# A change to a kernel

A Trainium2 kernel in raw Bass. Each change is traced through the code before it is run; then its result is given, and at the end why.

## The inputs

From the reference program:

~~~python
D_MODEL = 2048
BATCH = 1
SEQ = 256
DEPTH = 1
D_SSD = 2048
SSD_HEAD_DIM = 64
SSD_HEADS = D_SSD // SSD_HEAD_DIM
SSD_GROUPS = 4
SSD_STATE = 128
CONV_K = 5
CONV_CH = D_SSD + 2 * SSD_GROUPS * SSD_STATE
CHUNK = 128
ATT_HEADS = 16
ATT_HEAD_DIM = 64
ATT_V_DIM = 2 * ATT_HEAD_DIM
Q_COLS = 2 * ATT_HEADS * ATT_HEAD_DIM
V_COLS = ATT_HEADS * ATT_V_DIM
Q_BLOCK = 128
ROPE_THETA = 10000.0
N_BRANCHES = 2
IN_SPLITS = (D_SSD, CONV_CH, 2 * SSD_HEADS, Q_COLS, Q_COLS, V_COLS, N_BRANCHES * D_MODEL)
IN_COLS = sum(IN_SPLITS)
SPLIT_POINTS = [int(s) for s in np.cumsum(IN_SPLITS)[:-1]]
PEER_HEADS = 8
PEER_NKEYS = 128
PEER_EXPERTS = PEER_NKEYS * PEER_NKEYS
PEER_KEY_DIM = 256
PEER_HALF = PEER_KEY_DIM // 2
PEER_TOPK = 16
TOK_BLOCK = 128
PLE_DIM = 256
EPS = 1e-6
kernel_name = 'hybrid_ssd_diffattn_peer_block'
~~~

The reference program's inputs, by name, type and shape:

~~~text
x: float32 [1, 256, 2048]
p: float32 [1, 1, 256, 256]
positions: int32 [1, 256]
norm1_g: float32 [1, 2048]
w_in: float32 [1, 2048, 15424]
conv_w: float32 [1, 5, 3072]
conv_b: float32 [1, 3072]
a_log_f: float32 [1, 32]
a_log_b: float32 [1, 32]
dt_bias_f: float32 [1, 32]
dt_bias_b: float32 [1, 32]
d_skip: float32 [1, 32]
ssd_norm_g: float32 [1, 2048]
q_norm_g: float32 [1, 64]
k_norm_g: float32 [1, 64]
lam_q1: float32 [1, 64]
lam_k1: float32 [1, 64]
lam_q2: float32 [1, 64]
lam_k2: float32 [1, 64]
subln_g: float32 [1, 128]
w_ssd_br: float32 [1, 2048, 2048]
w_att_br: float32 [1, 2048, 2048]
w_out: float32 [1, 2048, 2048]
norm2_g: float32 [1, 2048]
peer_wq: float32 [1, 2048, 2048]
peer_keys: float32 [1, 8, 2, 128, 128]
peer_u: float32 [1, 16384, 2048]
peer_v: float32 [1, 16384, 2048]
norm3_g: float32 [1, 2048]
ple_gate_w: float32 [1, 2048, 2048]
ple_up_w: float32 [1, 256, 2048]
~~~

## The kernel

This version passes the check below. Parts that the changes do not touch are left out, as marked.

~~~python
from contextlib import ExitStack
import concourse.bass as bass
import numpy as np
from concourse import mybir
F32 = mybir.dt.float32
F32R = mybir.dt.float32r
I32 = mybir.dt.int32
U32 = mybir.dt.uint32
ALU = mybir.AluOpType
ACT = mybir.ActivationFunctionType
AX = mybir.AxisListType
P = 128
D = 2048
TT = 2
S = TT * P
KC = D // P
SSD_HEADS, SSD_DIM, GROUPS, STATE = 32, 64, 4, 128
HPG = SSD_HEADS // GROUPS
CONV_K = 5
XBC = (D + 2 * GROUPS * STATE) // P
ATT_HEADS, ATT_DIM = 16, 64
EXPERT_HEADS, NKEYS, TOPK = 8, 128, 16
PICKS = EXPERT_HEADS * TOPK
PLE = 256
EPS = 1e-6
LAM_INIT = 0.2
SCALE = ATT_DIM ** -0.5
LOWEST = -3.0e38
SLOTS = 8
NB = 512
PIECE = 2 * NB
RING = 4
AHEAD = 2
STAGES = [("xbc", 6), ("q", 4), ("k", 4), ("v", 4), ("z", 4), ("gates", 8),
          ("ssd_out", 4), ("att_out", 4), ("w_out", 4), ("peer_q", 4), ("ple_gate", 4)]
FIRST = {}
_n = 0
for _name, _k in STAGES:
    FIRST[_name] = _n
    _n += _k
BLOCKS = _n
PIECES = 8 * BLOCKS
XT_0 = 57
SSD_0, SSD_STEP = 62, 10
NORM_0, NORM_STEP = 82, 4
ATT_0, ATT_STEP = 150, 4
O_NORM = 219
Y_NORM = 179
X_NORM = 339
KEYS_0 = 350
TURNS = {1: FIRST["ssd_out"], 2: FIRST["att_out"], 3: FIRST["w_out"], 4: FIRST["peer_q"]}
G1, GS, G2, G3, GA, CW = 0, 16, 32, 48, 64, 65
CB = CW + XBC * CONV_K
COLS = CB + XBC
R_DTB, R_ALOG, R_DSKIP, R_QG, R_KG, R_LAM, R_INV = 0, 64, 128, 160, 224, 288, 544
ROWS = 576
class Steps:
    def __init__(self, eng, sem):
        self.eng, self.sem, self.n = eng, sem, 0
    def mark(self, ins):
        ins.then_inc(self.sem, 1)
        self.n = self.n + 1
    def wait(self):
        self.eng.wait_ge(self.sem, self.n)
def turn_step(s, late):
    for k, first in TURNS.items():
        m = s - late - 8 * first
        if -8 <= m < -2:
            return k, m + 8
        if 2 <= m < 4:
            return k, m + 4
    return None
def build(nc, x, wall, wdt_in, cols, rows, pos, g2, keys_t, peer_u, peer_v, p_t, ple_up, out):
    ctx = ExitStack()
    with ctx:
        def sb(name, shape, dt=F32):
            return ctx.enter_context(nc.sbuf_tensor(name, shape, dt))
        def sem(name):
            return ctx.enter_context(nc.semaphore(name))
# ... lines 80 to 98 left out
        def carve(at, *shapes):
            views = []
            for shape in shapes:
                n = int(np.prod(shape))
                v = small[:, at:at + n]
                if len(shape) > 1:
                    names = "abcd"[:len(shape)]
                    v = v.rearrange("p (" + " ".join(names) + ") -> p " + " ".join(names),
                                    **dict(zip(names, shape)))
                views.append(v)
                at += n
            return views
# ... lines 111 to 117 left out
        v16, i16, i16f, sc16, ps16, psf, ef, esum, picks, gate, dots = carve(
            0, (KC, TOPK), (KC, TOPK), (KC, TOPK), (EXPERT_HEADS, TOPK), (EXPERT_HEADS, TOPK),
            (2, PICKS), (2, PICKS), (2, EXPERT_HEADS), (TT, PICKS), (TT, PICKS), (TT, PICKS))
        i16, ps16, picks = i16.bitcast(U32), ps16.bitcast(U32), picks.bitcast(I32)
        PS = ctx.enter_context(nc.psum_tensor("PS", [P, 8 * NB], F32))
        def blk(first, n=1):
            return work[:, first * D:(first + n) * D]
        def bank(b, n=1):
            return PS[:, b * NB:(b + n) * NB]
        def tiles(v):
            return v.rearrange("p (t d) -> p t d", t=TT)
        def by_block(v):
            return v.rearrange("p (b t n) -> p b t n", t=TT, n=NB)
# ... lines 131 to 136 left out
        used = sem("used")
        banks_free = sem("banks_free")
        own_act = sem("own_act")
# ... lines 140 to 148 left out
        turned_lo = sem("turned_lo")
# ... lines 150 to 205 left out
        h2_ready = sem("h2_ready")
# ... lines 207 to 213 left out
        row_in = [sem(f"row_in{k}") for k in range(SLOTS)]
        row_free = sem("row_free")
# ... lines 216 to 218 left out
        ple_out = sem("ple_out")
# ... lines 220 to 247 left out
        h2 = tiles(blk(8, 2))
# ... lines 249 to 255 left out
        slot = blk(0, SLOTS).rearrange("p (n d) -> p n d", n=SLOTS)
# ... lines 257 to 259 left out
        JUNK = [7, 3, 0, 0]
        def head_src(n):
            return qkv[:, 4 * (n // 8) + (n % 8) // 2, n % 2, :]
        def head_cols(w, t, h):
            return qkv[:, 4 * w + h // 4, t, (h % 4) * P:(h % 4 + 1) * P]
        def gates_of(b):
            return mixed[:, b] if b < 4 else g_att[:, b - 4]
        def ssd_step(s):
            return (s - SSD_0) // SSD_STEP, (s - SSD_0) % SSD_STEP
        def att_step(s):
            return (s - ATT_0) // ATT_STEP, (s - ATT_0) % ATT_STEP
        def norm_step(s):
            return (s - NORM_0) // NORM_STEP, (s - NORM_0) % NORM_STEP
        def read_out(s, j=1):
            if s % 8 != j or s < 8:
                return None, 0, 0
            n = s // 8 - 1
            name = [m for m, k in STAGES if FIRST[m] <= n][-1]
            return name, n - FIRST[name], n % 2
        block = ctx.enter_context(nc.Block())
        @block.sync
        def _(sp):
# ... lines 282 to 285 left out
            with sp.Fori(1, PIECES // RING) as g:
                for k in range(RING):
                    sp.wait_ge(lo_split, RING * g - RING + k + 1)
                    sp.dma_start(w_raw[:, k, :], wall[bass.ds(RING * g + k, 1)]
                                 .rearrange("o p n -> (o p) n")).then_inc(raw_in[k], 16)
            with sp.Fori(0, D // NB) as b:
                sp.wait_ge(out_ready, b + 1)
                sp.dma_start(out[:, :, bass.ds(b * NB, NB)].rearrange("t p n -> p t n"),
                             x1[:, :, bass.ds(b * NB, NB)]).then_inc(stored, 16)
            sp.wait_ge(stored, 16 * (D // NB))
        @block.gpsimd
        def _(pool):
# ... lines 298 to 313 left out
            def heads(v):
                return v.rearrange("p (h d) -> p h d", h=HPG)
            def per_head(v, n):
                return v.unsqueeze(2).to_broadcast([P, HPG, n])
# ... lines 318 to 321 left out
                def steps_of_a(r, m):
                    if n:
                        pool.wait_ge(seg_sum, 2 * n - 1 + r)
                    pool.tensor_tensor(rh[:, r], m[:, :].unsqueeze(1).to_broadcast([P, HPG, P]),
                                       per_head(av[:, c, 32 * r + g * HPG:32 * r + (g + 1) * HPG], P),
                                       ALU.mult).then_inc(rh_ready, 1)
# ... lines 328 to 352 left out
            for t in range(TT):
                pool.wait_ge(x_scaled, t + 1)
                pool.tensor_tensor(h2[:, t, :], h2[:, t, :], g2_sb, ALU.mult).then_inc(h2_ready, 1)
            done = 0
            for t in range(TT):
                for table in (peer_u, peer_v):
                    with pool.Fori(0, PICKS // (2 * SLOTS)) as i:
                        for half in range(2):
                            first = done + half * SLOTS + 2 * SLOTS * i
                            pool.wait_ge(row_free, first + 1)
                            if table is peer_u and half == 0:
                                pool.wait_ge(picked, EXPERT_HEADS * t + i + 1)
# ... lines 365 to 368 left out
                            for s in range(SLOTS):
                                pool.wait_ge(row_free, first + s + 1)
                                if done == 0 and half == 0 and s == 5:
                                    pool.wait_ge(h2_ready, TT)
                                if done == 0 and half == 0 and s == 6:
                                    pool.wait_ge(key_sum, 4)
                                pool.sem_inc(gathers_due, 1)
                                k = half * SLOTS + s
                                pool.indirect_dma_start(
                                    slot[:, s, :], None, table[:, :],
                                    bass.IndirectOffsetOnAxis(ap=staged[:, k:k + 1], axis=0),
                                ).then_inc(row_in[s], 16)
                    done += PICKS
                    if done == 2 * PICKS:
# ... lines 383 to 386 left out
        def _(act):
            act.sem_inc(used, RING)
            act.sem_inc(banks_free, 4)
            act.dma_start(colc[:, :], cols).then_inc(small_in, 16)
            act.dma_start(rowc[:, :], rows[0:1, :].to_broadcast([P, ROWS])).then_inc(small_in, 16)
            act.dma_start(pos_i[:, :], pos).then_inc(small_in, 16)
            act.dma_start(wdt, wdt_in).then_inc(small_in, 16)
            def hi(n):
                act.wait_ge(raw_in[n % RING], 16 * (n // RING + 1))
                act.wait_ge(used, n + 1)
                if n == RING - 1:
                    act.wait_ge(dt_sum, 1)
                act.activation(w_hi[:, n % RING, :], w_raw[:, n % RING, :], ACT.Copy).then_inc(hi_split, 1)
            def square(k, t, src):
                if t:
                    act.wait_ge(own_act, k + 1)
                ins = act.activation(bank(0, 4) if (k, t) == (3, 0) else blk(JUNK[k]), src[:, t, :],
                                     ACT.Square, accum_out=stat[:, k, 0, t:t + 1])
                ins.then_inc(squares if t else own_act, 1)
            def root(k):
                act.wait_ge(means, k + 1)
                act.activation(stat[:, k, 2, :], stat[:, k, 1, :], ACT.Sqrt).then_inc(roots, 1)
            def gain(k, c):
                at = GA if k == 2 else {0: G1, 1: GS, 4: G2, 5: G3}[k] + c
                return colc[:, at:at + 1]
            def turn(k, m):
                act.wait_ge(turned, 8 * k + m + 1)
                if k == 3:
                    act.activation(act_hi[:, 2 * m:2 * m + 2, :],
                                   bank(4 + m % 4).rearrange("p (c s) -> p c s", c=2), ACT.Copy)\
                        .then_inc(turned_hi, 1)
                    return
                for c in range(2):
                    ins = act.activation(act_hi[:, 2 * m + c, :], bank(4 + m % 4)[:, c * S:(c + 1) * S],
                                         ACT.Copy, scale=gain(k, 2 * m + c))
                ins.then_inc(turned_hi, 1)
            def xbc_rows(b, parity):
                act.wait_ge(pad_zero, 2)
                for m in range(2):
                    act.activation(pad[:, 4 * parity + 2 * m:4 * parity + 2 * m + 2, 2:2 + S],
                                   bank(2 * parity + m).rearrange("p (m s) -> p m s", m=2),
                                   ACT.Copy).then_inc(banks_free, 1)
# ... lines 429 to 510 left out
            def beside(s):
                if s < 56:
                    beside_xbc(s)
                elif s < ATT_0 - 2:
                    beside_ssd(s)
                elif s < 232:
                    beside_att(s)
                name, b, parity = read_out(s)
                out_banks = [bank(2 * parity + t) for t in range(TT)]
                if name == "xbc":
                    xbc_rows(b, parity)
                if name in ("q", "k", "v"):
                    for t in range(TT):
                        act.activation(qkv[:, 4 * ("q", "k", "v").index(name) + b, t, :], out_banks[t],
                                       ACT.Copy).then_inc(banks_free, 1)
                if name == "z":
                    if b == 0:
                        act.wait_ge(roped, 16)
                    if b >= 2:
                        act.wait_ge(y_gated, b - 1)
                    for t in range(TT):
                        act.activation(z_tmp[:, parity, t, :], out_banks[t], ACT.Silu).then_inc(banks_free, 1)
                if name == "gates":
                    if b == 0:
                        act.wait_ge(y_done, 8)
                    if b == 4:
                        act.wait_ge(qk_turned, ATT_HEADS)
                    for t in range(TT):
                        act.activation(gates_of(b)[:, t, :], out_banks[t], ACT.Sigmoid).then_inc(banks_free, 1)
                due = turn_step(s, 2)
                if due:
                    turn(*due)
                if s in (X_NORM, X_NORM + 2):
                    act.wait_ge(banks_free, 4 + 2 * FIRST["peer_q"])
                    square(2, (s - X_NORM) // 2, x1)
                if s == X_NORM + 6:
                    root(2)
                if s in (X_NORM + 11, X_NORM + 13):
                    t = (s - X_NORM - 11) // 2
                    act.wait_ge(inverses, 3)
                    act.wait_ge(turned_lo, 32)
                    act.activation(h2[:, t, :], x1[:, t, :], ACT.Copy, scale=stat[:, 2, 3, t:t + 1])\
                        .then_inc(x_scaled, 1)
                if name == "peer_q":
                    pq_rows(b, parity)
                name, b, parity = read_out(s, 5)
                if name == "peer_q":
                    key_rows(b)
            def key_rows(b):
                act.wait_ge(key_sum, b + 1)
                if b == 0:
                    act.wait_ge(inverses, 3)
                if b >= 2:
                    act.wait_ge(picked, 2 * b - 2)
                for t, dst in ((0, scores_0[:, b % 2]), (1, scores_1[:, b])):
                    act.activation(dst, bank(4 + 2 * (b % 2) + t).rearrange("p (n k) -> p n k", n=4),
                                   ACT.Copy, scale=stat[:, 2, 3, t:t + 1]).then_inc(key_out, 1)
            def pq_rows(b, parity):
                if b == 0:
                    act.wait_ge(head_ms, 18)
                if b >= 2:
                    act.wait_ge(key_sum, b - 1)
                for m in range(2):
                    act.activation(pq[:, b % 2, 2 * m:2 * m + 2, :],
                                   bank(2 * parity + m).rearrange("p (m s) -> p m s", m=2), ACT.Copy)\
                        .then_inc(banks_free, 1)
            for n in range(AHEAD):
                hi(n)
            act.wait_ge(x_in[0], 16)
            square(0, 0, x_sb)
            act.wait_ge(small_in, 64)
            act.activation(w_hi[:, RING - 1, :], wdt, ACT.Copy).then_inc(dt_hi, 1)
            root(0)
            for m in range(8):
                turn(0, m)
            for s in range(8 * FIRST["ple_gate"]):
                hi(s + AHEAD)
                beside(s)
            act.wait_ge(used, RING + 8 * FIRST["ple_gate"])
            pq_rows(3, 1)
            key_rows(3)
            def turn5(t):
                for m in range(4):
                    act.wait_ge(turned, 40 + 4 * t + m + 1)
                    for c in range(4):
                        ins = act.activation(act_hi[:, 4 * m + c, t * P:(t + 1) * P],
                                             bank(4 + m)[:, c * P:(c + 1) * P], ACT.Copy,
                                             scale=gain(5, 4 * m + c))
                    ins.then_inc(turned_hi, 1)
            for t in range(TT):
                act.wait_ge(top_sub, (t + 1) * EXPERT_HEADS)
                act.activation(gate[:, t, :], gate[:, t, :], ACT.Exp).then_inc(top_exp, 1)
                act.wait_ge(row_free, SLOTS + (2 * t + 1) * PICKS)
                act.activation(dots[:, t, :], dots[:, t, :], ACT.Gelu).then_inc(gelued, 1)
                if t == 0:
                    act.wait_ge(row_free, SLOTS + 2 * PICKS)
                    turn5(0)
                    for b in range(D // NB):
                        act.wait_ge(ple_sum, b + 1)
                        act.activation(up_sb[:, b], tiles(bank(2 * (b % 2), 2)), ACT.Copy).then_inc(ple_out, 1)
                    act.wait_ge(ple_out, 4)
                    square(3, 0, x1)
            act.wait_ge(row_free, SLOTS + 4 * PICKS)
            turn5(1)
            square(3, 1, x1)
            for s in range(8 * FIRST["ple_gate"], PIECES + 8):
                if s + AHEAD < PIECES:
                    hi(s + AHEAD)
                if s == 8 * FIRST["ple_gate"] + 3:
                    root(3)
                name, b, parity = read_out(s, 1)
                if name == "ple_gate":
                    act.wait_ge(used, RING + 8 * (s // 8))
                    if b == 0:
                        act.wait_ge(inverses, 4)
                    if b >= 2:
# ... lines 627 to 631 left out
        def _(dve):
            own = Steps(dve, own_dve)
            dve.sem_inc(row_free, SLOTS)
            def step(ins):
                own.mark(ins)
                own.wait()
            def lo(n):
                dve.wait_ge(hi_split, n + 1)
                dve.tensor_tensor(w_lo[:, n % RING, :], w_raw[:, n % RING, :],
                                  w_hi[:, n % RING, :].bitcast(F32), ALU.subtract).then_inc(lo_split, 1)
            def mean(k):
                if k == 0:
                    dve.wait_ge(own_act, 1)
                else:
                    dve.wait_ge(squares, k)
                dve.tensor_scalar(stat[:, k, 1, :], stat[:, k, 0, :], 1.0 / D, EPS, ALU.mult, ALU.add)\
                    .then_inc(means, 1)
            def inverse(k):
                dve.wait_ge(roots, k + 1)
                dve.reciprocal(stat[:, k, 3, :], stat[:, k, 2, :]).then_inc(inverses, 1)
                dve.wait_ge(inverses, k + 1)
            def gain(k, c):
                at = GA if k == 2 else {0: G1, 1: GS, 4: G2, 5: G3}[k] + c
                return colc[:, at:at + 1]
            def turn(k, m):
                dve.wait_ge(turned_hi, 8 * k + m + 1)
                if k == 3:
                    dve.tensor_tensor(act_lo[:, 2 * m:2 * m + 2, :],
                                      bank(4 + m % 4).rearrange("p (c s) -> p c s", c=2),
                                      act_hi[:, 2 * m:2 * m + 2, :].bitcast(F32), ALU.subtract)\
                        .then_inc(turned_lo, 1)
                    return
                for c in range(2):
                    ins = dve.scalar_tensor_tensor(
                        out=act_lo[:, 2 * m + c, :], in0=bank(4 + m % 4)[:, c * S:(c + 1) * S],
                        scalar=gain(k, 2 * m + c), in1=act_hi[:, 2 * m + c, :].bitcast(F32),
                        op0=ALU.mult, op1=ALU.subtract)
                ins.then_inc(turned_lo, 1)
            def dt_before():
                dve.wait_ge(dt_turned, 1)
                step(dve.tensor_tensor(dtt[:, 0, :].rearrange("p (t h) -> p t h", t=TT),
                                       bank(5)[:, 0:TT * 64].rearrange("p (t h) -> p t h", t=TT),
                                       rowc[:, R_DTB:R_DTB + 64].unsqueeze(1).to_broadcast([P, TT, 64]),
                                       ALU.add))
                dve.scalar_tensor_tensor(out=dtt[:, 1, :], in0=dtt[:, 0, :], scalar=-1.0, in1=dtt[:, 0, :],
                                         op0=ALU.mult, op1=ALU.max).then_inc(dt_abs, 1)
# ... lines 678 to 696 left out
            def rotary_angles(k):
                C1, C2 = 6.28125, 0.0019350051879882812
                C3 = 6.283185307179586 - C1 - C2
                MAGIC, PI = 1.5 * 2.0 ** 23, 3.1415925
# ... lines 701 to 720 left out
            def lambda_sums():
                step(dve.tensor_tensor(lamp, rowc[:, R_LAM:R_LAM + 128].rearrange("p (k d) -> p k d", k=2),
                                       rowc[:, R_LAM + 128:R_LAM + 256].rearrange("p (k d) -> p k d", k=2),
                                       ALU.mult))
                dve.tensor_reduce(lam[:, 0:2], lamp, AX.X, ALU.add).then_inc(lam_sum, 1)
# ... lines 726 to 781 left out
            def heads(v):
                return v.rearrange("p (h d) -> p h d", h=HPG)
            def per_head(v):
                return v.unsqueeze(2).to_broadcast([P, HPG, SSD_DIM])
            def outputs(n):
                g, c = n // TT, n % TT
                dve.wait_ge(y_sum, n + 1)
                step(dve.tensor_tensor(heads(ytmp), heads(bank(7)), per_head(ex[:, c, g * HPG:(g + 1) * HPG]),
                                       ALU.mult))
                step(dve.tensor_tensor(ytmp, ytmp, bank(6), ALU.add))
                dve.wait_ge(skip_ready, n + 1)
                dve.tensor_tensor(xt[:, c, g * NB:(g + 1) * NB], ytmp, xsk, ALU.add).then_inc(y_done, 1)
            def decayed_cb(n, r):
                dve.wait_ge(seg_exp, 2 * n + r + 1)
                dve.tensor_tensor(em[:, r], em[:, r], cbm[:, r, :].unsqueeze(1).to_broadcast([P, HPG, P]),
                                  ALU.mult).then_inc(em_ready, 1)
            def eight(v):
                return v.rearrange("p (h d) -> p h d", h=8)
            def head_norm(n):
                dve.wait_ge(head_sq, n + 1)
                step(dve.tensor_reduce(hstat[:, 0, 0:8], eight(sq), AX.X, ALU.add))
                dve.tensor_scalar(hstat[:, 1, 0:8], hstat[:, 0, 0:8], 1.0 / ATT_DIM, EPS,
                                  ALU.mult, ALU.add).then_inc(head_ms, 1)
# ... lines 805 to 843 left out
            def maxima(h):
                dve.wait_ge(scored, h + 1)
                for j in range(2):
                    own.mark(dve.tensor_reduce(mx[:, h % 2, 2 * j:2 * j + 2], tiles(bank(5 + j)), AX.X,
                                               ALU.max))
                own.wait()
                if h >= 2:
                    dve.wait_ge(expd, h - 1)
                dve.tensor_scalar(nmx[:, h % 2, :], mx[:, h % 2, :], -SCALE, None, ALU.mult).then_inc(maxed, 1)
            def combine(h):
                dve.wait_ge(expd, h + 1)
# ... lines 855 to 907 left out
            def beside(s):
                if s < 56:
                    beside_xbc(s)
                elif s < ATT_0 - 2:
                    beside_ssd(s)
                elif s < 232:
                    beside_att(s)
                name, b, parity = read_out(s, 2)
                if name == "z":
                    dve.wait_ge(banks_free, 4 + 2 * (FIRST["z"] + b + 1))
                    y = xt[:, :, b * NB:(b + 1) * NB]
                    dve.tensor_tensor(y, y, z_tmp[:, parity], ALU.mult).then_inc(y_gated, 1)
                name, b, parity = read_out(s)
                out_banks = [bank(2 * parity + t) for t in range(TT)]
                if name in ("ssd_out", "att_out", "w_out"):
                    dve.wait_ge(used, RING + 8 * (s // 8))
                if name == "ssd_out":
                    for t in range(TT):
                        dve.scalar_tensor_tensor(out=mixed[:, b, t, :], in0=out_banks[t],
                                                 scalar=stat[:, 1, 3, t:t + 1], in1=mixed[:, b, t, :],
                                                 op0=ALU.mult, op1=ALU.mult).then_inc(banks_free, 1)
                if name == "att_out":
                    for t in range(TT):
                        dve.tensor_tensor(g_att[:, b, t, :], g_att[:, b, t, :], out_banks[t], ALU.mult)\
                            .then_inc(banks_free, 1)
                    dve.wait_ge(banks_free, 4 + 2 * (FIRST["att_out"] + b + 1))
                    dve.tensor_tensor(mixed[:, b], mixed[:, b], g_att[:, b], ALU.add).then_inc(mixed_ready, 1)
                if name == "w_out":
                    if b == 0:
                        dve.wait_ge(x_again, 32)
                    for t in range(TT):
                        xb = x1[:, t, b * NB:(b + 1) * NB]
                        dve.tensor_tensor(xb, xb, out_banks[t], ALU.add).then_inc(banks_free, 1)
                due = turn_step(s, 2)
                if due:
                    turn(*due)
                if s == X_NORM + 4:
                    mean(2)
                if s == X_NORM + 8:
                    inverse(2)
                b, at = (s - KEYS_0) // 8, (s - KEYS_0) % 8
                if b == 0 and at == 0:
                    step(dve.tensor_copy(iota_f[:, :], iota_i[:, :]))
                if b == 0:
                    key_steps(b, at)
            def top16(rows):
                for r in range(2):
                    eight_at = slice(8 * r, 8 * r + 8)
                    for src, vals, idx in rows:
                        own.mark(dve.max(vals[:, eight_at], src))
                    own.wait()
                    for src, vals, idx in rows:
                        own.mark(dve.max_index(idx[:, eight_at], vals[:, eight_at], src))
                    own.wait()
                    if r == 0:
                        for src, vals, idx in rows:
                            own.mark(dve.match_replace(src, vals[:, 0:8], src, LOWEST))
                        own.wait()
            def best_keys(t, h):
                dve.wait_ge(key_out, 2 * (h // 2) + t + 1)
                src = (scores_0[:, (h // 2) % 2], scores_1[:, h // 2])[t]
                top16([(src[:, 2 * (h % 2) + k, :], v16[:, 2 * h + k, :], i16[:, 2 * h + k, :])
                       for k in range(2)])
            def best_sums(t, h):
                a0, a1 = v16[:, 2 * h, :], v16[:, 2 * h + 1, :]
                step(dve.tensor_tensor(cand.rearrange("p (a b) -> p a b", a=TOPK),
                                       a0.unsqueeze(2).to_broadcast([P, TOPK, TOPK]),
                                       a1.unsqueeze(1).to_broadcast([P, TOPK, TOPK]), ALU.add))
                top16([(cand, sc16[:, h, :], ps16[:, h, :])])
                dve.tensor_scalar(gate[:, t, h * TOPK:(h + 1) * TOPK], sc16[:, h, :], sc16[:, h, 0:1], None,
                                  ALU.subtract).then_inc(top_sub, 1)
            def experts(t, h):
                n = 2 * TOPK
                at = slice(h * TOPK, h * TOPK + n)
                pk = picks[:, t, at]
                pos16 = ps16.rearrange("p h k -> p (h k)")[:, at].bitcast(I32)
                step(dve.tensor_copy(i16f[:, 2 * h:2 * h + 4, :], i16[:, 2 * h:2 * h + 4, :]))
                for k in range(2):
                    if k == 0:
                        step(dve.tensor_scalar(pk, pos16, 4, None, ALU.logical_shift_right))
                    else:
                        step(dve.tensor_scalar(pk, pos16, TOPK - 1, None, ALU.bitwise_and))
                    step(dve.tensor_copy(psf[:, k, at], pk))
                    step(dve.tensor_tensor(onehot, psf[:, k, at].unsqueeze(2).to_broadcast([P, n, TOPK]),
                                           iota_f[:, :].unsqueeze(1).to_broadcast([P, n, TOPK]), ALU.is_equal))
                    oh = onehot.rearrange("p (h k) c -> p h k c", h=2)
                    ii = i16f.rearrange("p (h k) c -> p h k c", k=2)[:, h:h + 2, k, :]
                    step(dve.tensor_tensor(oh, oh, ii.unsqueeze(2).to_broadcast([P, 2, TOPK, TOPK]), ALU.mult))
                    step(dve.tensor_reduce(ef[:, k, at], onehot, AX.X, ALU.add))
                step(dve.scalar_tensor_tensor(out=psf[:, 0, at], in0=ef[:, 0, at], scalar=float(NKEYS),
                                              in1=ef[:, 1, at], op0=ALU.mult, op1=ALU.add))
                dve.tensor_copy(pk, psf[:, 0, at]).then_inc(picked, 2)
            def softmax(t):
                dve.wait_ge(top_exp, t + 1)
                g3 = gate[:, t, :].rearrange("p (h k) -> p h k", h=EXPERT_HEADS)
                step(dve.tensor_reduce(esum[:, 0, :], g3, AX.X, ALU.add))
                step(dve.reciprocal(esum[:, 1, :], esum[:, 0, :]))
                step(dve.tensor_tensor(g3, g3, esum[:, 1, :].unsqueeze(2).to_broadcast([P, EXPERT_HEADS, TOPK]),
                                       ALU.mult))
            def key_steps(b, at):
                if at in (1, 3):
                    best_keys(0, 2 * b + at // 2)
                if at in (2, 4):
                    best_sums(0, 2 * b + at // 2 - 1)
                if at == 5:
                    experts(0, 2 * b)
            def between_rows(n):
                rest = [(b, at) for b in range(1, 4) for at in range(1, 6)]
                if n < len(rest):
                    key_steps(*rest[n])
                    return
                h, at = 2 * ((n - len(rest)) // 5), (n - len(rest)) % 5
                if h >= EXPERT_HEADS:
                    return
                if at in (0, 2):
                    best_keys(1, h + at // 2)
                if at in (1, 3):
                    best_sums(1, h + at // 2)
                if at == 4:
                    experts(1, h)
            for b in range(2):
                dve.memset(pad[:, 4 * b:4 * b + 4, :], 0.0).then_inc(pad_zero, 1)
            for n in range(AHEAD):
                lo(n)
            dve.wait_ge(dt_hi, 1)
            dve.tensor_tensor(w_lo[:, RING - 1, :], wdt, w_hi[:, RING - 1, :].bitcast(F32), ALU.subtract)\
                .then_inc(dt_lo, 1)
            dve.wait_ge(x_in[1], 16)
            step(dve.scalar_tensor_tensor(out=blk(6), in0=x_sb[:, 1, :], scalar=1.0, in1=x_sb[:, 1, :],
                                          op0=ALU.mult, op1=ALU.mult, accum_out=stat[:, 0, 0, 1:2]))
            mean(0)
            inverse(0)
            for t in range(TT):
                ins = dve.tensor_scalar(x_sb[:, t, :], x_sb[:, t, :], stat[:, 0, 3, t:t + 1], None, ALU.mult)
            ins.then_inc(h_ready, 1)
            dve.wait_ge(small_in, 64)
            for m in range(8):
                turn(0, m)
            for s in range(8 * FIRST["ple_gate"]):
                lo(s + AHEAD)
                beside(s)
            def turn5(t):
                for m in range(4):
                    dve.wait_ge(turned_hi, 40 + 4 * t + m + 1)
                    for c in range(4):
                        ins = dve.scalar_tensor_tensor(
                            out=act_lo[:, 4 * m + c, t * P:(t + 1) * P], in0=bank(4 + m)[:, c * P:(c + 1) * P],
                            scalar=gain(5, 4 * m + c),
                            in1=act_hi[:, 4 * m + c, t * P:(t + 1) * P].bitcast(F32),
                            op0=ALU.mult, op1=ALU.subtract)
                    ins.then_inc(turned_lo, 1)
            rows_used = 0
            for t in range(TT):
                def dot(i, s, at):
                    dve.wait_ge(row_in[s], 16 * (rows_used // SLOTS) + 16 * i + 16)
                    dve.scalar_tensor_tensor(out=slot[:, s, :], in0=slot[:, s, :], scalar=1.0,
                                             in1=h2[:, t, :], op0=ALU.mult, op1=ALU.mult,
                                             accum_out=dots[:, t, at]).then_inc(row_free, 1)
                dve.wait_ge(h2_ready, TT)
                if t == 0:
                    for i in range(PICKS // SLOTS):
                        for s in range(SLOTS):
                            dot(i, s, slice(i * SLOTS + s, i * SLOTS + s + 1))
                            if s % 4 == 1:
                                between_rows(2 * i + s // 4)
                else:
                    with dve.Fori(0, PICKS // SLOTS) as i:
                        for s in range(SLOTS):
                            dot(i, s, bass.ds(i * SLOTS + s, 1))
                rows_used += PICKS
                softmax(t)
                dve.wait_ge(gelued, t + 1)
                step(dve.tensor_tensor(dots[:, t, :], dots[:, t, :], gate[:, t, :], ALU.mult))
                def add(i, s, at):
                    dve.wait_ge(row_free, SLOTS + rows_used + SLOTS * i + s)
                    dve.wait_ge(row_in[s], 16 * (rows_used // SLOTS) + 16 * i + 16)
                    dve.scalar_tensor_tensor(out=x1[:, t, :], in0=slot[:, s, :], scalar=dots[:, t, at],
                                             in1=x1[:, t, :], op0=ALU.mult, op1=ALU.add)\
                        .then_inc(row_free, 1)
                for i in range(2 * (1 - t)):
                    for s in range(SLOTS):
                        add(i, s, slice(i * SLOTS + s, i * SLOTS + s + 1))
                        if s % 4 == 1:
                            between_rows(2 * (PICKS // SLOTS + i) + s // 4)
                with dve.Fori(2 * (1 - t), PICKS // SLOTS) as i:
                    for s in range(SLOTS):
                        add(i, s, bass.ds(i * SLOTS + s, 1))
                rows_used += PICKS
                turn5(t)
            for s in range(8 * FIRST["ple_gate"], PIECES + 8):
                if s + AHEAD < PIECES:
                    lo(s + AHEAD)
                if s == 8 * FIRST["ple_gate"] + 2:
                    mean(3)
                if s == 8 * FIRST["ple_gate"] + 5:
                    inverse(3)
                name, b, parity = read_out(s, 2)
                if name == "ple_gate":
                    dve.wait_ge(banks_free, 4 + 2 * (s // 8))
                    dve.wait_ge(ple_out, b + 1)
                    step(dve.tensor_tensor(g_ple[:, parity], g_ple[:, parity], up_sb[:, b], ALU.mult))
                    xs = x1[:, :, b * NB:(b + 1) * NB]
                    dve.tensor_tensor(xs, xs, g_ple[:, parity], ALU.add).then_inc(out_ready, 1)
        @block.tensor
        def _(pe):
            def mm(out_, lhs, rhs, start, stop, shared=False):
                return nc.tensor.matmul(out_, lhs, rhs, start=start, stop=stop, skip_group_check=shared)
            def source(k, t, c):
                if k == 0:
                    return x_sb[:, t, c * P:(c + 1) * P]
                if k == 1:
                    return xt[:, t, c * P:(c + 1) * P]
                if k == 2:
                    return qkv[:, c // 4, t, (c % 4) * P:(c % 4 + 1) * P]
                if k == 3:
                    return mixed[:, c // 4, t, (c % 4) * P:(c % 4 + 1) * P]
                return x1[:, t, c * P:(c + 1) * P]
            def turn(k, m):
                if k == 0 and m == 0:
                    pe.wait_ge(h_ready, 1)
                if k == 1 and m == 0:
                    pe.wait_ge(y_gated, 4)
                    pe.wait_ge(o_done, ATT_HEADS)
                if k == 2 and m == 0:
                    pe.wait_ge(o_ready, 2)
                if k == 3:
                    pe.wait_ge(mixed_ready, m // 2 + 1)
                if k == 4:
                    pe.wait_ge(banks_free, 4 + 2 * (FIRST["w_out"] + m // 2 + 1))
                if 8 * k + m >= 4:
                    pe.wait_ge(turned_lo, 8 * k + m - 3)
                for c in range(2):
                    for t in range(TT):
                        ins = pe.transpose(bank(4 + m % 4)[:, c * S + t * P:c * S + (t + 1) * P],
                                           source(k, t, 2 * m + c), ident[:, :])
                ins.then_inc(turned, 1)
            def products(s):
                b, j = s // 8, s % 8
                name = [m for m, k in STAGES if FIRST[m] <= b][-1]
                if j == 0:
                    pe.wait_ge(banks_free, 2 * b + 2)
                for k, first in TURNS.items():
                    if b == first:
                        pe.wait_ge(turned_lo, 8 * k + j + 1)
                if b == 0:
                    pe.wait_ge(turned_lo, j + 1)
                if name == "ple_gate" and b == FIRST[name]:
                    pe.wait_ge(turned_lo, 44 + j // 2 + 1)
                pe.wait_ge(lo_split, s + 1)
                for cc in range(2):
                    c = 2 * j + cc
                    wh = w_hi[:, s % RING, cc * NB:(cc + 1) * NB]
                    wl = w_lo[:, s % RING, cc * NB:(cc + 1) * NB]
                    if name in ("xbc", "peer_q"):
                        for m in range(4):
                            o = bank(2 * (b % 2) + m // 2)[:, (m % 2) * S:(m % 2 + 1) * S]
                            cut = slice(m * P, (m + 1) * P)
                            mm(o, wh[:, cut], act_hi[:, c, :], c == 0 and m % 2 == 0, False, True)
                            mm(o, wh[:, cut], act_lo[:, c, :], False, False, True)
                            ins = mm(o, wl[:, cut], act_hi[:, c, :], False, c == KC - 1, True)
                    else:
                        for t in range(TT):
                            o, cut = bank(2 * (b % 2) + t), slice(t * P, (t + 1) * P)
                            mm(o, act_hi[:, c, cut], wh, c == 0, False)
                            mm(o, act_hi[:, c, cut], wl, False, False)
                            ins = mm(o, act_lo[:, c, cut], wh, False, c == KC - 1)
                ins.then_inc(used, 1)
            def dt_products():
                pe.wait_ge(turned_lo, 8)
                pe.wait_ge(dt_lo, 1)
                o = bank(4)[0:64, 0:S]
                for c in range(KC):
                    w = slice(c * 64, (c + 1) * 64)
                    mm(o, w_hi[:, RING - 1, w], act_hi[:, c, :], c == 0, False)
                    mm(o, w_hi[:, RING - 1, w], act_lo[:, c, :], False, False)
                    ins = mm(o, w_lo[:, RING - 1, w], act_hi[:, c, :], False, c == KC - 1)
                ins.then_inc(dt_sum, 1)
            def turn_dt():
                pe.wait_ge(dt_out, 1)
                for t in range(TT):
                    ins = pe.transpose(bank(5)[:, t * 64:(t + 1) * 64], dt_rows[0:64, t * P:(t + 1) * P],
                                       ident[0:64, 0:64])
                ins.then_inc(dt_turned, 1)
# ... lines 1191 to 1258 left out
            def scores(h):
                pe.wait_ge(qk_out, h + 1)
                if h:
                    pe.wait_ge(expd, h)
                for j in range(2):
                    rows_j = slice(ATT_DIM * j, ATT_DIM * (j + 1))
                    for t in range(TT):
                        ins = mm(bank(5 + j)[:, t * S:(t + 1) * S],
                                 qkt[rows_j, h % 2, t * P:(t + 1) * P], qkt[rows_j, h % 2, S:2 * S], True, True)
                ins.then_inc(scored, 1)
            def turn_att(h):
                pe.wait_ge(att_ready, h + 1)
                pe.wait_ge(qk_out, min(h + 3, ATT_HEADS))
                for t in range(TT):
                    for kc in range(2):
                        ins = pe.transpose(bank(4)[:, kc * S + t * P:kc * S + (t + 1) * P],
                                           att[:, h % 2, t, kc * P:(kc + 1) * P], ident[:, :])
                ins.then_inc(att_turned, 1)
            def times_v(h):
                pe.wait_ge(att_out, h + 1)
                if h:
                    pe.wait_ge(o_done, h)
                for t in range(TT):
                    for kc in range(2):
                        ins = mm(bank(7)[:, t * P:(t + 1) * P],
                                 att_t[:, h % 2, kc * S + t * P:kc * S + (t + 1) * P],
                                 head_cols(2, kc, h), kc == 0, kc == 1)
                ins.then_inc(o_sum, 1)
# ... lines 1287 to 1300 left out
            def key_products(b):
                pe.wait_ge(keys_in, 16)
                pe.wait_ge(banks_free, 4 + 2 * (FIRST["peer_q"] + b + 1))
                if b == 0:
                    pe.wait_ge(turned_lo, 40)
                if b >= 2:
                    pe.wait_ge(key_out, 2 * b - 2)
                for t in range(TT):
                    for n in range(4):
                        ins = mm(bank(4 + 2 * (b % 2) + t)[:, n * NKEYS:(n + 1) * NKEYS],
                                 pq[:, b % 2, n, t * P:(t + 1) * P], keys_sb[:, 4 * b + n, :], True, True)
                ins.then_inc(key_sum, 1)
# ... lines 1313 to 1315 left out
            for s in range(8 * FIRST["ple_gate"]):
# ... lines 1317 to 1324 left out
                if s < ATT_0 - 3:
                    beside_ssd(s)
                else:
                    beside_att(s)
                due = turn_step(s, 0)
# ... lines 1330 to 1335 left out
            def ple_products():
                pe.wait_ge(ple_in, 32)
                pe.wait_ge(key_out, 8)
                for b in range(D // NB):
                    if b >= 2:
                        pe.wait_ge(ple_out, b - 1)
                    for t in range(TT):
                        for c in range(2):
                            ins = mm(bank(2 * (b % 2) + t), pt_sb[:, c, t * P:(t + 1) * P],
                                     up_sb[:, b, c, :], c == 0, c == 1)
                    ins.then_inc(ple_sum, 1)
            for t in range(TT):
                pe.wait_ge(row_free, SLOTS + 2 * (t + 1) * PICKS)
                for m in range(4):
                    if t:
                        pe.wait_ge(turned_lo, 40 + m + 1)
                    elif m == 0:
                        pe.wait_ge(key_out, 8)
                    for c in range(4):
                        ins = pe.transpose(bank(4 + m)[:, c * P:(c + 1) * P], source(5, t, 4 * m + c),
                                           ident[:, :])
                    ins.then_inc(turned, 1)
                if t == 0:
                    ple_products()
            pe.wait_ge(ple_out, 4)
            for s in range(8 * FIRST["ple_gate"], PIECES):
                products(s)
def _columns(m, nblocks):
    return m.reshape(8, 2, P, nblocks, NB).transpose(3, 0, 2, 1, 4).reshape(nblocks * 8, P, PIECE)
def kernel(**inputs):
    import numpy as np
    import concourse.bacc as bacc
    from concourse.bass_utils import run_bass_kernel_spmd
    a = {k: np.asarray(v) for k, v in inputs.items()}
    w_in = a["w_in"][0]
    at = np.cumsum([0, D, XBC * P, 2 * SSD_HEADS, D, D, D, 2 * D])
    z, xbc, dt, q, k, v, gates = (w_in[:, at[n]:at[n + 1]] for n in range(7))
    parts = {"xbc": xbc, "z": z, "q": q, "k": k, "v": v, "gates": gates,
             "ssd_out": a["w_ssd_br"][0], "att_out": a["w_att_br"][0], "w_out": a["w_out"][0],
             "peer_q": a["peer_wq"][0], "ple_gate": a["ple_gate_w"][0]}
    wall = np.concatenate([_columns(parts[name], n) for name, n in STAGES])
    def chunks(g):
        return g.reshape(-1, P).T
# ... lines 1379 to 1405 left out
    args = [nc.dram_tensor(n, v.shape, mybir.dt.from_np(v.dtype), kind="ExternalInput").ap()
            for n, v in arrays.items()]
    out = nc.dram_tensor("out", (TT, P, D), F32, kind="ExternalOutput").ap()
# ... lines 1409 to 1412 left out
~~~

## The check

Each version is built for the chip and then run in the instruction-level simulator with its race detector on. The run must end, and the outputs must be finite and agree with the reference within bounds. A version can fail by a data race, a semaphore race, a deadlock, NaN or inf, wrong values, a read of memory that it has not written, or a refusal by the build. The simulator fills memory that was never written with NaN and refuses most reads of bytes that still belong to an earlier tile.

## Change 1, to the kernel above

~~~diff
--- before.py
+++ after.py
@@ -48,6 +48,7 @@
 Y_NORM = 179
 X_NORM = 339
 KEYS_0 = 350
+EARLY = [359, 361, 362, 364, 365, 367]
 TURNS = {1: FIRST["ssd_out"], 2: FIRST["att_out"], 3: FIRST["w_out"], 4: FIRST["peer_q"]}
 G1, GS, G2, G3, GA, CW = 0, 16, 32, 48, 64, 65
 CB = CW + XBC * CONV_K
@@ -400,7 +401,7 @@
             def square(k, t, src):
                 if t:
                     act.wait_ge(own_act, k + 1)
-                ins = act.activation(bank(0, 4) if (k, t) == (3, 0) else blk(JUNK[k]), src[:, t, :],
+                ins = act.activation(bank(4, 4) if (k, t) == (3, 0) else blk(JUNK[k]), src[:, t, :],
                                      ACT.Square, accum_out=stat[:, k, 0, t:t + 1])
                 ins.then_inc(squares if t else own_act, 1)
             def root(k):
@@ -588,6 +589,8 @@
                 beside(s)
             act.wait_ge(used, RING + 8 * FIRST["ple_gate"])
             pq_rows(3, 1)
+            hi(8 * FIRST["ple_gate"] + 2)
+            hi(8 * FIRST["ple_gate"] + 3)
             key_rows(3)
             def turn5(t):
                 for m in range(4):
@@ -608,13 +611,13 @@
                     for b in range(D // NB):
                         act.wait_ge(ple_sum, b + 1)
                         act.activation(up_sb[:, b], tiles(bank(2 * (b % 2), 2)), ACT.Copy).then_inc(ple_out, 1)
-                    act.wait_ge(ple_out, 4)
+                    act.wait_ge(turned_lo, 44)
                     square(3, 0, x1)
             act.wait_ge(row_free, SLOTS + 4 * PICKS)
             turn5(1)
             square(3, 1, x1)
             for s in range(8 * FIRST["ple_gate"], PIECES + 8):
-                if s + AHEAD < PIECES:
+                if 8 * FIRST["ple_gate"] + RING <= s + AHEAD < PIECES:
                     hi(s + AHEAD)
                 if s == 8 * FIRST["ple_gate"] + 3:
                     root(3)
@@ -950,6 +953,11 @@
                     step(dve.tensor_copy(iota_f[:, :], iota_i[:, :]))
                 if b == 0:
                     key_steps(b, at)
+                if s in EARLY:
+                    n = EARLY.index(s)
+                    if n == 0:
+                        dve.wait_ge(h2_ready, TT)
+                    dot(0, 0, 0, n, slice(n, n + 1))
             def top16(rows):
                 for r in range(2):
                     eight_at = slice(8 * r, 8 * r + 8)
@@ -1011,6 +1019,11 @@
                     best_sums(0, 2 * b + at // 2 - 1)
                 if at == 5:
                     experts(0, 2 * b)
+            def dot(t, before, i, s, at):
+                dve.wait_ge(row_in[s], 16 * (before // SLOTS) + 16 * i + 16)
+                dve.scalar_tensor_tensor(out=slot[:, s, :], in0=slot[:, s, :], scalar=1.0,
+                                         in1=h2[:, t, :], op0=ALU.mult, op1=ALU.mult,
+                                         accum_out=dots[:, t, at]).then_inc(row_free, 1)
             def between_rows(n):
                 rest = [(b, at) for b in range(1, 4) for at in range(1, 6)]
                 if n < len(rest):
@@ -1056,24 +1069,21 @@
                             in1=act_hi[:, 4 * m + c, t * P:(t + 1) * P].bitcast(F32),
                             op0=ALU.mult, op1=ALU.subtract)
                     ins.then_inc(turned_lo, 1)
+            lo(8 * FIRST["ple_gate"] + 2)
+            lo(8 * FIRST["ple_gate"] + 3)
             rows_used = 0
             for t in range(TT):
-                def dot(i, s, at):
-                    dve.wait_ge(row_in[s], 16 * (rows_used // SLOTS) + 16 * i + 16)
-                    dve.scalar_tensor_tensor(out=slot[:, s, :], in0=slot[:, s, :], scalar=1.0,
-                                             in1=h2[:, t, :], op0=ALU.mult, op1=ALU.mult,
-                                             accum_out=dots[:, t, at]).then_inc(row_free, 1)
-                dve.wait_ge(h2_ready, TT)
                 if t == 0:
                     for i in range(PICKS // SLOTS):
                         for s in range(SLOTS):
-                            dot(i, s, slice(i * SLOTS + s, i * SLOTS + s + 1))
+                            if i or s >= len(EARLY):
+                                dot(0, 0, i, s, slice(i * SLOTS + s, i * SLOTS + s + 1))
                             if s % 4 == 1:
                                 between_rows(2 * i + s // 4)
                 else:
                     with dve.Fori(0, PICKS // SLOTS) as i:
                         for s in range(SLOTS):
-                            dot(i, s, bass.ds(i * SLOTS + s, 1))
+                            dot(t, rows_used, i, s, bass.ds(i * SLOTS + s, 1))
                 rows_used += PICKS
                 softmax(t)
                 dve.wait_ge(gelued, t + 1)
@@ -1095,7 +1105,7 @@
                 rows_used += PICKS
                 turn5(t)
             for s in range(8 * FIRST["ple_gate"], PIECES + 8):
-                if s + AHEAD < PIECES:
+                if 8 * FIRST["ple_gate"] + RING <= s + AHEAD < PIECES:
                     lo(s + AHEAD)
                 if s == 8 * FIRST["ple_gate"] + 2:
                     mean(3)
@@ -1141,7 +1151,7 @@
                         ins = pe.transpose(bank(4 + m % 4)[:, c * S + t * P:c * S + (t + 1) * P],
                                            source(k, t, 2 * m + c), ident[:, :])
                 ins.then_inc(turned, 1)
-            def products(s):
+            def products(s, only=None):
                 b, j = s // 8, s % 8
                 name = [m for m, k in STAGES if FIRST[m] <= b][-1]
                 if j == 0:
@@ -1152,7 +1162,7 @@
                 if b == 0:
                     pe.wait_ge(turned_lo, j + 1)
                 if name == "ple_gate" and b == FIRST[name]:
-                    pe.wait_ge(turned_lo, 44 + j // 2 + 1)
+                    pe.wait_ge(turned_lo, (40 if only == 0 else 44) + j // 2 + 1)
                 pe.wait_ge(lo_split, s + 1)
                 for cc in range(2):
                     c = 2 * j + cc
@@ -1166,12 +1176,13 @@
                             mm(o, wh[:, cut], act_lo[:, c, :], False, False, True)
                             ins = mm(o, wl[:, cut], act_hi[:, c, :], False, c == KC - 1, True)
                     else:
-                        for t in range(TT):
+                        for t in range(TT) if only is None else (only,):
                             o, cut = bank(2 * (b % 2) + t), slice(t * P, (t + 1) * P)
                             mm(o, act_hi[:, c, cut], wh, c == 0, False)
                             mm(o, act_hi[:, c, cut], wl, False, False)
                             ins = mm(o, act_lo[:, c, cut], wh, False, c == KC - 1)
-                ins.then_inc(used, 1)
+                if only != 0:
+                    ins.then_inc(used, 1)
             def dt_products():
                 pe.wait_ge(turned_lo, 8)
                 pe.wait_ge(dt_lo, 1)
@@ -1347,8 +1358,8 @@
             for t in range(TT):
                 pe.wait_ge(row_free, SLOTS + 2 * (t + 1) * PICKS)
                 for m in range(4):
-                    if t:
-                        pe.wait_ge(turned_lo, 40 + m + 1)
+                    if t and m == 0:
+                        pe.wait_ge(own_act, 4)
                     elif m == 0:
                         pe.wait_ge(key_out, 8)
                     for c in range(4):
@@ -1357,8 +1368,10 @@
                     ins.then_inc(turned, 1)
                 if t == 0:
                     ple_products()
-            pe.wait_ge(ple_out, 4)
-            for s in range(8 * FIRST["ple_gate"], PIECES):
+                    pe.wait_ge(ple_out, 4)
+                for s in range(8 * FIRST["ple_gate"], 8 * FIRST["ple_gate"] + RING):
+                    products(s, t)
+            for s in range(8 * FIRST["ple_gate"] + RING, PIECES):
                 products(s)
 def _columns(m, nblocks):
     return m.reshape(8, 2, P, nblocks, NB).transpose(3, 0, 2, 1, 4).reshape(nblocks * 8, P, PIECE)
~~~

### Trace

1. The hunks, in order.
   - `EARLY = [359, 361, 362, 364, 365, 367]`: a new Python list.
   - `square`: the (3, 0) junk output moves from banks 0-3 to banks 4-7.
   - Scalar, after the loop: `hi(370)` and `hi(371)` come between `pq_rows(3, 1)` and `key_rows(3)`. They touch w_hi slots 2 and 3 and `hi_split`.
   - Scalar: the `ple_out` 4 wait before `square(3, 0, x1)` becomes `turned_lo` 44.
   - Scalar tail: `hi` only from piece 372.
   - Vector `beside`: six early `dot` calls, touching slots 0-5, `h2`, `dots`, `row_in`, `row_free`. `dot` moves up and takes `t, before`.
   - Vector: `lo(370)`, `lo(371)` before the rows. The per-t `h2_ready` wait goes, and the first six dots are skipped. The tail `lo` starts at 372.
   - Tensor: `products(s, only)`, where pass 0 has no `used` increment and waits for 40 + j//2 + 1. The t=1 transposes wait for `own_act` 4. Pieces 368-371 run once per t.

2. Numbers. The stage sizes give FIRST["peer_q"] = 42, FIRST["ple_gate"] = 46, 8 * 46 = 368, and PIECES = 400. The main loop covers s = 0..367, so every EARLY step is reached.

3. Are slots 0-5 filled without help from a later Vector instruction? The first half of the pool's first trip waits `row_free` 1..8 (preset to 8) and `picked` 1. `picked` gets +2 from `experts(0, 0)` at s = 355. Slot 5 also waits `h2_ready` 2, which the pool itself raises before the gathers. That needs `x_scaled`, set by Scalar at s = 350 and 352. The `key_sum` 4 wait stands only before slot 6, and EARLY stops at slot 5. The Vector queue blocked at s = 359 on `row_in[0]` therefore depends on nothing behind it. The staging lines of the pool are left out but not changed.

4. Early dot counts. `dot(0, 0, 0, n, ...)` waits `row_in[n]` for 16, the value of the first gather into that slot. After six dots `row_free` is 14. The loop skips (i=0, s<6) and continues with s=6, giving 15. Trip i=1, s=0 waits 32, as before. For t=1, `before` = 256 gives 16*32 + 16*i + 16, the old value. The order of increments is unchanged, so the pool's `first + s + 1` still names the right dot. `between_rows` sits outside the `if`, so its calls at s = 1 and 5 of trip 0 remain.

5. Is `h2` read before it is ready, now that the wait in the t loop is gone? The n == 0 early dot waits `h2_ready` for 2. Both t rows are covered by that value and the Vector queue is in order.

6. Does the earlier write into `dots` hit live data? In the printed carve the sizes are 768 + 256 + 512 + 16 + 256 + 256, so `dots` begins at element 2064 of `small`, beside `gate`, which `best_sums` already writes at s = 352. The printed views do not overlap it. Other carves are left out (111-117 among them), and no printed line reads a view of those lines after s = 359. The name `dot` is bound in the Vector body before the main loop calls `beside`.

7. `hi(370)` waits `raw_in[2]` for 16*93. The sync DMA of piece 370 needs `lo_split` 367, met by `lo(366)` at s = 364. It also waits `used` 371; Scalar has already waited 372. `hi(371)` needs `used` 372, which is the same value. Slots 2 and 3 of w_hi are thus no longer read. `lo(370)` waits `hi_split` 371, which carries that order to w_lo.

8. Can Vector block at `lo(371)` while Scalar waits for Vector? Before those `hi` calls Scalar passes `key_rows(2)` at s = 365 (`picked` 2, raised at 355) and `pq_rows(3, 1)` (`key_sum` 2). `key_rows(3)` wants `picked` 4, which comes from `between_rows` later. The two `hi` calls stand ahead of it, so the order is free of a cycle.

9. Tail counters. At s = 368 and 369, pieces 370 and 371 are skipped. At s = 370, `hi(372)` waits `used` 373, that is products(368, 1). Each piece is split once, and `hi_split` and `lo_split` stay in step. The loader's wait for piece 372 is `lo_split` 369, satisfied after the same piece's slot was consumed.

10. Tensor pass 0. After `ple_products` it waits `ple_out` 4, so Scalar has read banks 0-3. `products(368, 0)` waits `banks_free` 94 and 96 are given. `turned_lo` is 41, 41, 42, 42 for j = 0..3. Chunk c lies in group m = c // 4 = j // 2, so 41 covers c = 0..3 and 42 covers c = 4..7. `lo_split` 372 comes from step 7. Only bank 0 and token columns 0:128 are used.

11. Does bank 0's partial sum survive until pieces 372-375? Between lie the transposes into banks 4-7, the pass for t=1 into bank 1, and `square(3, 0)`. The last now writes `bank(4, 4)`, and `square(3, 1)` writes `blk(0)`. Per the Trainium skill a first matmul clears only the written bits of its own bank, so bank 1's c == 0 start and the transposes leave bank 0 alone. Later pieces add with start false, and c == 15 stops both groups. Open groups beside transposes in other banks already occur in the main loop.

12. Banks 4-7 now have a new Scalar writer. Is it ordered against the other users? Vector reads them in `turn5(0)`, whose last increment makes `turned_lo` 44, and Scalar waits exactly that. Scalar's own reads finished earlier, since `turned_lo` 44 follows `turned_hi` 44. Tensor's next writes are the t=1 transposes: m = 0 waits `own_act` 4, and m = 1..3 follow on the same queue.

13. Is `own_act` 4 really square(3, 0)? `square(k, 0)` adds one for k = 0, 1, 2, 3, and `square(3, 1)` itself waits `own_act` k + 1 = 4. The replaced waits 40 + m + 1 ≤ 44 are implied, since Scalar passed 44 before that square.

14. Could Tensor wait on Scalar while Scalar waits on Tensor? Scalar's 44 needs the t=0 transposes, already issued, and Vector's `turn5(0)`, which stands before the t=1 rows. Tensor's pass 0 needs only 42. Later `turn5(1)` writes columns 128:256 of `act_hi` and `act_lo`, disjoint from what pass 0 reads.

15. `used` counts. Pass 0 adds none and pass 1 adds four, so 376 is reached after piece 371 and the readout wait RING + 8 * (s // 8) keeps its meaning. The skill says matmuls finish in program order, so pass 1's increment also covers pass 0's reads of the weight slot. `mean(3)` waits `squares` 3, raised by `square(3, 1)` ahead of Scalar's tail.

16. Operands: the new calls use the same shapes and dtypes as the old ones; a Scalar write of fp32 into four PSUM banks was there before at banks 0-3. Values are unchanged, because each token's products keep their order within a bank.

17. Weighing: no fault found. The riskiest new access is the Scalar junk write to banks 4-7, closed by `act.wait_ge(turned_lo, 44)` before it and `pe.wait_ge(own_act, 4)` after it. The left-out carves of `small` remain a small doubt for the early `dots`. The forecast is that the version passes.

Verdict before the run: it passes the check (chance of passing: 88 in 100).

### Result

The version passed the check.

## Why change 1 passed

A near version deadlocked:

~~~text
DeadlockException: Deadlock detected!
simulate(): machine quiescent with 19 timeline(s) still parked — deadlock:
  core 0 I-12985: parked on SemWait { wait: SyncWait { sync_type: semaphore, id: 195, ant_name: Some("row_free"), wait_mode: sem_ge_imm, wait_value: Some(264), wait_reg: None }, receive_overhead_ns: 12 }
  core 0 I-13497: parked on SemWait { wait: SyncWait { sync_type: semaphore, id: 109, ant_name: Some("lo_split"), wait_mode: sem_ge_reg, wait_value: None, wait_reg: Some("SP_tmp_83") }, receive_overhead_ns: 0 }
[cut]
~~~

From that version to this one:

~~~diff
--- before.py
+++ after.py
@@ -590,7 +590,7 @@
             act.wait_ge(used, RING + 8 * FIRST["ple_gate"])
             pq_rows(3, 1)
-            key_rows(3)
             hi(8 * FIRST["ple_gate"] + 2)
             hi(8 * FIRST["ple_gate"] + 3)
+            key_rows(3)
             def turn5(t):
                 for m in range(4):
~~~

The easiest place to break was the order of `hi(8 * FIRST["ple_gate"] + 2)`, `hi(8 * FIRST["ple_gate"] + 3)` and `key_rows(3)` on Scalar. `key_rows(3)` waits `picked` for 2 * 3 - 2 = 4. By then `experts(0, 0)` has given 2; the next 2 come from `experts(0, 2)`, which Vector reaches only in `between_rows`, after `lo(370)` and `lo(371)`. Those wait `hi_split` for 371 and 372, raised by the two `hi` calls.

With `key_rows(3)` first, Scalar waits on Vector and Vector on Scalar for ever. With the `hi` calls first, their own waits (`raw_in`, and `used` up to 372, already passed) need nothing behind them, so the cycle is gone.

The near version's printed waits are consequences; the part of the message that is printed does not name the Scalar and Vector pair. `row_free` 264 = 8 + 2 * 128 is likely Tensor's wait for the t = 0 rows. The register wait on `lo_split` is likely the loader for piece 374, needing 371 when `lo(369)` had left 370.

The deciding rule comes from the code: each engine's stream stops at an unmet wait, so two streams must not each wait for a later instruction of the other. No run on a chip is shown.

The trace in hindsight. The forecast was right. Step 8 decided it: it set `key_rows(3)` and its `picked` 4 against the `hi` calls, and saw that standing ahead of it keeps the order free of a cycle. The near version deadlocks on exactly that order. Recounted: piece 370 needs `lo_split` 367, `hi(371)` needs `used` 372, `dots` begins at 2064, the tail's `hi(372)` needs `used` 373. Step 13's count for k = 1 rests on a call in left-out lines, though the printed wait `own_act` k + 1 supports it; step 6 leaves other carves of `small` unseen, and step 3 the staging lines. The pass settles for the simulator the doubt about `dots` and the junk write to banks 4-7.

To carry over. When splits or other producers are moved ahead of a long stretch on two engines, list every wait standing before them on each queue, and check that none needs work the other engine does only after consuming what is moved.
